# A change to a kernel

A Trainium2 kernel in raw Bass. Each change is traced through the code before it is run; then its result is given, and at the end why.

## The inputs

From the reference program:

~~~python
D_MODEL = 1024
BATCH = 1
SEQ = 256
DEPTH = 1
DEC_BATCH = 1
DEC_SEQ = 1024
PAST_LEN = 128
GRID_W = 64
NA_HEADS = 8
NA_HEAD_DIM = 64
NA_WIDTH = NA_HEADS * NA_HEAD_DIM
NA_KH_MAX = 8
NA_KW = 16
HG_HEADS = 4
HG_HEAD_DIM = 128
HG_WIDTH = HG_HEADS * HG_HEAD_DIM
HG_CHUNK = 64
N_EXPERTS = 16
EC_FACTOR = 2
D_FF = 2 * D_MODEL
IN_WIDTH = 3 * NA_WIDTH + 5 * HG_WIDTH + 2 * D_MODEL
ALPHA = (2 * DEPTH) ** 0.25
BETA = (8 * DEPTH) ** -0.25
LN_EPS = 1e-5
RMS_EPS = 1e-6
NEG_BIG = -1e30
F_MIN = 1e-30
kernel_name = 'hybrid_na_hgrn2_ec_encoder'
_drawn_inputs = setup_inputs
def setup_inputs(seed: int = 0) -> dict:
    key = jax.random.key(seed)
    ks = jax.random.split(key, 21)
    nrm = lambda k, shape, s: jax.random.normal(k, shape, jnp.float32) * s
    return {
        'x_prompt': nrm(ks[0], (BATCH, SEQ, D_MODEL), 1.0),
        'x_sample': nrm(ks[1], (DEC_BATCH, DEC_SEQ, D_MODEL), 1.0),
        'ln_in_g': 1.0 + nrm(ks[2], (D_MODEL,), 0.02),
        'ln_in_b': nrm(ks[3], (D_MODEL,), 0.02),
        'w_in': nrm(ks[4], (DEPTH, D_MODEL, IN_WIDTH), D_MODEL ** -0.5),
        'na_rpb': nrm(ks[5], (DEPTH, NA_HEADS, 2 * NA_KH_MAX - 1, 2 * NA_KW - 1), 0.1),
        'hg_lb_fwd': nrm(ks[6], (DEPTH, HG_WIDTH), 0.1),
        'hg_lb_bwd': nrm(ks[7], (DEPTH, HG_WIDTH), 0.1),
        'hg_norm_g': 1.0 + nrm(ks[8], (DEPTH, HG_WIDTH), 0.02),
        'w_branch_na': nrm(ks[9], (DEPTH, NA_WIDTH, D_MODEL), NA_WIDTH ** -0.5),
        'w_branch_hg': nrm(ks[10], (DEPTH, HG_WIDTH, D_MODEL), HG_WIDTH ** -0.5),
        'w_out': nrm(ks[11], (DEPTH, D_MODEL, D_MODEL), BETA * D_MODEL ** -0.5),
        'ln1_g': 1.0 + nrm(ks[12], (DEPTH, D_MODEL), 0.02),
        'ln1_b': nrm(ks[13], (DEPTH, D_MODEL), 0.02),
        'w_router': nrm(ks[14], (DEPTH, D_MODEL, N_EXPERTS), D_MODEL ** -0.5),
        'w_gate_e': nrm(ks[15], (DEPTH, N_EXPERTS, D_MODEL, D_FF), D_MODEL ** -0.5),
        'w_up_e': nrm(ks[16], (DEPTH, N_EXPERTS, D_MODEL, D_FF), D_MODEL ** -0.5),
        'w_down_e': nrm(ks[17], (DEPTH, N_EXPERTS, D_FF, D_MODEL), BETA * D_FF ** -0.5),
        'ln2_g': 1.0 + nrm(ks[18], (DEPTH, D_MODEL), 0.02),
        'ln2_b': nrm(ks[19], (DEPTH, D_MODEL), 0.02),
    }
def setup_inputs(seed=0):
    import zlib
    import numpy as np
    out = dict(_drawn_inputs(seed))
    spreads = {}
    factors = {'ln_in_b': 2.685,
     'na_rpb': 8.0,
     'hg_norm_g': 8.0,
     'ln1_g': 2.685,
     'ln2_g': 8.401,
     'ln2_b': 8.245,
     'ln1_b': 3.423}
    for name, (base, spread) in spreads.items():
        noise = np.random.default_rng([zlib.crc32(name.encode()), seed]).standard_normal(out[name].shape)
        drawn = base * np.exp(spread * noise) if base else spread * noise
        out[name] = __import__('jax').numpy.asarray(drawn.astype(out[name].dtype))
    for name, factor in factors.items():
        out[name] = (out[name] * factor).astype(out[name].dtype)
    return out
~~~

## The kernel

This version passes the check below. Parts that the changes do not touch are left out, as marked.

~~~python
import math
from contextlib import ExitStack
import concourse.bass as bass
from concourse import mybir
F32 = mybir.dt.float32
F32R = mybir.dt.float32r
I32 = mybir.dt.int32
U32 = mybir.dt.uint32
U8 = mybir.dt.uint8
ACT = mybir.ActivationFunctionType
ALU = mybir.AluOpType
AX = mybir.AxisListType
P = 128
D = 1024
KD = D // P
SEQS = ((0, 256), (256, 1024))
T = 1280
NT = T // P
GRID_W = 64
NA_HEADS, NA_DIM = 8, 64
KH, KW = 8, 16
HG_HEADS = 4
NAW = NA_HEADS * NA_DIM
HGW = HG_HEADS * P
IN_W = 3 * NAW + 5 * HGW + 2 * D
# ... lines 26 to 29 left out
CAPS = (2 * 256 // NE, 2 * 1024 // NE)
TOK = CAPS[0] + CAPS[1]
FF = 2 * D
# ... lines 33 to 37 left out
SLAB = 512
# ... lines 39 to 43 left out
        assert self.n in (0, self.per), (self.n, self.per)
# ... lines 45 to 48 left out
class Stage:
# ... lines 50 to 53 left out
    def sb(self, name, shape, dt=F32):
        return self.ctx.enter_context(self.nc.sbuf_tensor(f"{self.name}_{name}", shape, dt))
    def ps(self, name, shape, dt=F32):
        return self.ctx.enter_context(self.nc.psum_tensor(f"{self.name}_{name}", shape, dt))
# ... lines 58 to 72 left out
    last = max(lag for lag, _ in parts)
# ... lines 74 to 100 left out
FIRST_BLOCK = SEQS[0][1] // P
GRID_H = SEQS[1][1] // GRID_W
BLOCK_W = P // GRID_H
NBLOCK = GRID_W // BLOCK_W
NEAR = 5
NPROMPT = 6
assert GRID_H * BLOCK_W == P and KW == 2 * BLOCK_W and SEQS[1][0] == FIRST_BLOCK * P
def column_blocks(view):
    return view[:, SEQS[1][0]:T].rearrange("p (r b c) -> p b r c", r=GRID_H, c=BLOCK_W)
# ... lines 110 to 114 left out
def stage_front(nc, ident, x, g, b, xln, w_in, h, hT, qk, xs, ws, xT_hi, xT_lo, room, carry,
                stored, bias_on_pool, load_pair):
    NB, XB = len(stored), 3
# ... lines 118 to 132 left out
    assert ORDER[0] not in TURNED + HALVED and NT + 2 * LATE + 2 <= N and 2 * NT + 3 * (2 * NT - 1) < N
    with ExitStack() as ctx:
# ... lines 135 to 170 left out
        with nc.Block() as block:
            @block.sync
            def _(sp):
# ... lines 174 to 230 left out
                for i in range(NT - 2, N):
# ... lines 232 to 243 left out
                    if i == pair_at:
                        sp.wait_ge(mm_done, first[-2])
                        for m in range(slot[first[-2]] - NB, slot[first[-2]]):
                            sp.wait_ge(stored[m % NB], 16 * (m // NB + 1))
# ... lines 248 to 315 left out
            def _(act):
                def weight_hi(j, v):
# ... lines 318 to 320 left out
                    nc.scalar.activation(w_hi[j % 2][:, 4 * v:4 * v + 4, :], raw[:, v], ACT.Copy).then_inc(w_hi_done, 1)
# ... lines 322 to 326 left out
                def late_high(n):
# ... lines 328 to 330 left out
                    nc.scalar.activation(late_split[:, 0], late[:], ACT.Copy).then_inc(late_hi, 1)
# ... lines 332 to 337 left out
                def evict(i):
# ... lines 339 to 341 left out
                    if m >= NB:
                        act.wait_ge(stored[n], 16 * (m // NB))
                        if m - NB in high:
                            act.wait_ge(copied[(m - NB + 1) % NB], (m - NB + 1) // NB + 1)
                    src = acc[i % NB][:, 0:width(i)]
# ... lines 347 to 349 left out
                    else:
                        nc.scalar.activation(out[:, n, 0:width(i)], src, ACT.Copy).then_inc(copied[n], 1)
# ... lines 352 to 370 left out
            def _(dve):
# ... lines 372 to 393 left out
                def centre(t):
                    dve.wait_ge(var_ready, t + 1)
                    nc.vector.scalar_tensor_tensor(x_in[t % XB], x_in[t % XB], mv[:, t % 2, 0:1], g_all, ALU.subtract,
                                                   ALU.mult).then_inc(centred, 1)
# ... lines 398 to 412 left out
                def evict(i):
# ... lines 414 to 419 left out
                    if m >= NB:
                        dve.wait_ge(stored[n], 16 * (m // NB))
                    src = acc[i % NB][:, 0:width(i)]
# ... lines 423 to 426 left out
                    else:
                        nc.vector.tensor_copy(out[:, n, 0:width(i)], src).then_inc(copied[n], 1)
# ... lines 429 to 462 left out
SLOTS = 5
# ... lines 464 to 472 left out
def bias_tables(nc, rpb, padded, near, sb, steps, table, sems):
    zeroed, read, written, loaded, masked, stepped, near_written, near_loaded = sems
    W = 2 * GRID_W - 1
# ... lines 476 to 481 left out
    def on_pool(pool, wait_turn):
# ... lines 483 to 486 left out
        def load(head):
            pool.wait_ge(written, 16 * head + 16)
            for half in range(2):
                row = head * used + 1 - half
                src = bass.AP(padded, offset=row * GRID_W * W + GRID_W - 1,
                              ap=[[W - 1, GRID_W], [GRID_W * W, NPROMPT], [1, GRID_W]])
                pool.dma_start(prompt[half * GRID_W:(half + 1) * GRID_W, head], src).then_inc(loaded, 16)
        def spread_near(c):
            pool.dma_start(near.ap()[c].rearrange("x n c -> n x c"), steps[0:n_rows, :, BLOCK_W - 1 - c:2 * BLOCK_W - 1 - c])\
                .then_inc(near_written, 16)
        def load_near(r):
            top = min(max(r - KH // 2, 0), GRID_H - KH)
            src = bass.AP(near, offset=(top - r + KH - 1) * BLOCK_W,
                          ap=[[NEAR * n_rows * BLOCK_W, BLOCK_W], [per * BLOCK_W, NEAR * NA_HEADS], [1, KH * BLOCK_W]])
            to = sample[r * BLOCK_W:(r + 1) * BLOCK_W, :, :, top:top + KH].rearrange("p x h r c -> p (x h) (r c)")
            pool.dma_start(to, src).then_inc(near_loaded, 16)
        nc.gpsimd.memset(sb[0:n_rows, :], 0.0).then_inc(zeroed, 1)
        nc.gpsimd.memset(steps[0:n_rows], -NEG_BIG).then_inc(zeroed, 1)
        nc.gpsimd.memset(table[:, 0:SAMPLE_BIAS], -NEG_BIG).then_inc(zeroed, 1)
# ... lines 506 to 508 left out
        nc.gpsimd.tensor_scalar(sb[0:n_rows, :], sb[0:n_rows, :], -1.0, None, ALU.mult).then_inc(zeroed, 1)
        pool.wait_ge(zeroed, 4)
        wide = 2 * BLOCK_W - 1
        for x, (low, high) in enumerate(((0, wide), (BLOCK_W - 1, wide), (0, wide), (0, BLOCK_W - 1), (0, wide))):
            begin = at + (0, 0, BLOCK_W, 2 * BLOCK_W, 2 * BLOCK_W)[x]
            nc.gpsimd.tensor_copy(steps[0:n_rows, x, low:high], sb[0:n_rows, begin + low:begin + high]).then_inc(stepped, 1)
        pool.wait_ge(stepped, NEAR)
        for c in range(BLOCK_W):
            spread_near(c)
        for head in range(NA_HEADS):
            wait_turn(head)
            spread(head)
            if head == 0:
                pool.wait_ge(near_written, 16 * BLOCK_W)
# ... lines 523 to 534 left out
            pool.wait_ge(masked, n)
            nc.gpsimd.affine_select(out=rows[:, :, KW:], in_=rows[:, :, KW:], compare_op=ALU.is_gt, fill=-NEG_BIG,
                                    base=KW // 2 - KW, pattern=[[0, NA_HEADS * NPROMPT], [-1, at]],
                                    channel_multiplier=1).then_inc(masked, 1)
            n += 1
            pool.wait_ge(masked, n)
    return on_pool
def load_heads_of(sp, qk, hp, q, k_hi, k_lo, done):
    for u in range(2):
        head = slice((2 * hp + u) * NA_DIM, (2 * hp + u + 1) * NA_DIM)
        sp.dma_start(q[:, u, :].bitcast(F32), qk[0, :, head, :].rearrange("v d t -> d v t")).then_inc(done, 16)
# ... lines 546 to 570 stand in the diff
        t_ps = [s.ps(f"t{m}", [P, BANK]) for m in range(TBANKS)]
        o_ps = s.ps("o", [P, BANK])
        loaded, v_in = s.sems("loaded", 2), s.sems("v_in", 2)
        qk_done, biased, exp_done, inverted, normed = (s.sem(n) for n in ("qk_done", "biased", "exp", "inverted", "normed"))
        p_turned, p_copied, pv_done, o_copied = (s.sem(n) for n in ("p_turned", "p_copied", "pv_done", "o_copied"))
        q_grouped = s.sem("q_grouped")
        def queries_of(hp, u, t):
            return q[hp % 2][:, u, t * P:(t + 1) * P] if t < FIRST_BLOCK else \
                q_blocks[:, hp % 2, u, (t - FIRST_BLOCK) * P:(t - FIRST_BLOCK + 1) * P]
        def keys_of(view, near):
            return view[:, 0:FIRST_BLOCK * P] if near is None else column_blocks(view)[:, near]
        def key_tiles(near):
            return list(range(FIRST_BLOCK)) if near is None else list(range(FIRST_BLOCK + near.start, FIRST_BLOCK + near.stop))
        def count_of(g):
            return len(key_tiles(items[g][3])) * P
        def as_keys(flat, near):
            return flat if near is None else flat.rearrange("p (b n) -> p b n", n=P)
        s.clear_ended()
        with nc.Block() as block:
            @block.sync
            def _(sp):
                def load_qk(hp):
                    w = hp % 2
                    load_heads_of(sp, qk, hp, q[w], k_hi[w], k_lo[w], loaded[w])
                def load_v(hp):
                    cols = slice(COL_V + hp * P, COL_V + (hp + 1) * P)
                    sp.dma_start(v[:, hp % 2, 0:FIRST_BLOCK], h[0:FIRST_BLOCK * P, cols].rearrange("(t p) c -> p t c", p=P))\
                      .then_inc(v_in[hp % 2], 16)
                    grid = h[FIRST_BLOCK * P:T, cols].rearrange("(r b c) n -> b r c n", r=GRID_H, c=BLOCK_W)
# ... lines 600 to 606 stand in the diff
                load_v(1)
                for hp in range(2, NA_HEADS // 2):
                    sp.wait_ge(pv_done, (hp - 1) * PAIRS)
                    load_qk(hp)
                    load_v(hp)
                    store(hp - 2)
                load_filler(sp)
                sp.wait_ge(qk_done, (NA_HEADS // 2 - 1) * N)
                load_first_head(sp)
                for hp in range(NA_HEADS // 2 - 2, NA_HEADS // 2):
                    store(hp)
            @block.gpsimd
            def _(pool):
                for hp in range(NA_HEADS // 2):
                    w = hp % 2
                    if hp == 0:
                        pool.wait_ge(pair_in, 16 * 6)
# ... lines 624 to 627 left out
                    for u in range(2):
                        nc.gpsimd.tensor_copy(q_blocks[:, w, u].rearrange("p (b r c) -> p b r c", r=GRID_H, c=BLOCK_W),
                                              column_blocks(q[w][:, u])).then_inc(q_grouped, 1)
            @block.tensor
            def _(pe):
                def scores(g):
                    hp, u, t, near, _ = items[g]
                    w = hp % 2
                    if g == 0:
                        pe.wait_ge(pair_in, 16 * 6)
                    if g % N == 0 and hp >= 1:
                        pe.wait_ge(loaded[w], 16 * 6 * ((hp + 1) // 2))
                    if g >= SBANKS:
                        pe.wait_ge(biased, g - SBANKS + 1)
                    if t == FIRST_BLOCK:
                        pe.wait_ge(q_grouped, 2 * hp + u + 1)
                    to = s_ps[g % SBANKS][:, 0:count_of(g)]
                    q_t = queries_of(hp, u, t)
                    nc.tensor.matmul(to, q_t, keys_of(k_hi[w][:, u], near), start=True, stop=False)
                    nc.tensor.matmul(to, q_t, keys_of(k_lo[w][:, u], near), start=False, stop=True).then_inc(qk_done, 1)
                def turn(g):
                    pe.wait_ge(normed, g + 1)
                    if g >= TBANKS:
                        pe.wait_ge(p_copied, g - TBANKS + 1)
                    for c in range(0, count_of(g), P):
                        last = nc.tensor.transpose(t_ps[g % TBANKS][:, c:c + P], sc[:, g % SLOTS, c:c + P], ident[:])
                    last.then_inc(p_turned, 1)
                def values(i):
                    hp, _, _, near, _ = items[2 * i]
                    w = hp % 2
# ... lines 658 to 671 stand in the diff
                    for u in range(2):
                        if j < G // 2:
# ... lines 674 to 681 stand in the diff
                    hp, u, t, near, at = items[g]
                    n, count = g % SLOTS, count_of(g)
                    dve.wait_ge(qk_done, g + 1)
                    if g >= SLOTS:
                        dve.wait_ge(p_turned, g - SLOTS + 1)
                    head = 2 * hp + u
                    if near is None:
                        table_of = prompt_bias[:, head, at:at + count // GRID_W, :].rearrange("p n c -> p (n c)")
                    else:
                        table_of = sample_bias[:, at, head].rearrange("p x r c -> p x (r c)")
                    nc.vector.tensor_tensor_reduce(
                        as_keys(sc[:, n, 0:count], near), as_keys(s_ps[g % SBANKS][:, 0:count], near), table_of,
                        1.0, -NEG_BIG, ALU.add, ALU.min, nmax[:, n:n + 1]).then_inc(biased, 1)
                def invert(i):
                    dve.wait_ge(exp_done, 2 * i + 2)
                    both = slice(2 * i % SLOTS, 2 * i % SLOTS + 2)
                    nc.vector.reciprocal(inv[:, both], total[:, both]).then_inc(inverted, 1)
                def norm(g):
                    n, count = g % SLOTS, count_of(g)
# ... lines 701 to 725 stand in the diff
                    if j < G // 2:
                        bias(2 * j + 1)
                    if 1 <= j < G // 2 + 1:
                        norm(2 * j - 1)
            @block.scalar
            def _(act):
                def exp(g):
                    count, n = count_of(g), g % SLOTS
                    act.wait_ge(biased, g + 1)
                    nc.scalar.activation(sc[:, n, 0:count], sc[:, n, 0:count], ACT.Exp, bias=nmax[:, n:n + 1], scale=-1.0,
                                         accum_out=total[:, n:n + 1]).then_inc(exp_done, 1)
                def copy_p(g):
# ... lines 738 to 744 stand in the diff
                        copy_p(g - 4)
                    if g < G:
                        exp(g)
LEVELS = int(math.log2(P))
HALF = P // 2
GATHERED = LEVELS - 1
CHUNK_GROUPS = [(a, min(4, NT - a)) for a in range(0, NT, 4)]
PAIR_GROUPS = [(a, NT // 2) for a in range(0, NT, NT // 2)]
TAIL = 4
FIRST_HALVES = 8
HALVES_AT = {"pairs": (1, 2, 2, 2, 2, 2, 1, 1), "turned": 1, "added": 2}
def stage_recurrence(nc, ident, h, hT, xs, ws, lb, lb_in, o, room, carry, filling, o_stored,
                     head_in, aT_stored, load_first_weights):
    assert all(first % P == 0 and tokens % P == 0 for first, tokens in SEQS)
    starts = {first // P for first, _ in SEQS}
    ends = {(first + tokens) // P - 1 for first, tokens in SEQS}
    NG, PG = len(CHUNK_GROUPS), len(PAIR_GROUPS)
    ENTRIES = 1 + LEVELS
    STAGES = 1 + LEVELS
    WS, NR, NB = 3, 3, 3
    GC = NT // PG
    PAIRW = GC * HALF
# ... lines 767 to 772 left out
    with ExitStack() as ctx:
        s = Stage(nc, ctx, "hg")
        k = [carry[:, 0:2 * T].rearrange("p (d t) -> p d t", d=2), s.sb("k", [P, 2, T])[:]]
        qT = [carry[:, 2 * T:3 * T], room[:, 5 * T + SLAB:6 * T + SLAB]]
        v = [carry[:, 3 * T:4 * T].rearrange("p (c t) -> p c t", c=NT), s.sb("v", [P, NT, P])[:]]
        f = s.sb("f", [P, 2, T])
        F = [room[:, 0:2 * T].rearrange("p (d t) -> p d t", d=2), s.sb("F", [P, 2, T])[:]]
        blocks_of = [T >> n for n in range(1, LEVELS + 1)]
        spans = s.sb("spans", [P, 2 * sum(blocks_of)])
        W = s.sb("W", [P, WS, 2, T])
        kiT = room[:, 2 * T:4 * T].rearrange("p (d c t) -> p d c t", d=2, c=NT)
        S = s.sb("S", [P, 2, NT, P])
        A = room[:, 4 * T:5 * T]
        near = s.sb("near", [P, PG, PAIRW])
# ... lines 787 to 791 left out
        fout = [room[:, 5 * T:5 * T + SLAB], s.sb("fout", [P, SLAB])[:]]
# ... lines 793 to 796 left out
        (iota_done, q_done, z_opened, f_scaled, k_scaled, f_done, q_up, k_up, span_up, summed, k_taken, q_taken, l_mm, a_opened,
         a_done, a_placed, ki_turned, ki_copied, ds_mm, s_made, o_mm, o_copied, chain, lb_ready) = (s.sem(n) for n in (
# ... lines 799 to 841 left out
        with nc.Block() as block:
            @block.sync
            def _(sp):
# ... lines 845 to 870 left out
                def store_head(hd):
                    sp.wait_ge(o_copied, (hd + 1) * NG)
# ... lines 873 to 906 left out
            def _(pool):
                for w in range(2):
                    pool.wait_ge(aT_stored[w], 16 * (NA_HEADS // 4))
                nc.gpsimd.iota(rows_i, pattern=[[0, PAIRW]], base=0, channel_multiplier=1).then_inc(iota_done, 1)
                for side in range(2):
                    mine = slice(side * HALF, (side + 1) * HALF)
                    pool.wait_ge(iota_done, side + 1)
# ... lines 914 to 916 left out
            def _(pe):
# ... lines 918 to 940 left out
                def head(hd, w):
                    def wait_bank(e, g):
# ... lines 943 to 945 left out
                        entry, side = divmod(before, PG)
                        p, e = divmod(entry, ENTRIES)
                        if e == 0:
                            pe.wait_ge(a_opened, p * PG + side + 1)
                        elif e <= GATHERED:
                            pe.wait_ge(a_done, (p * GATHERED + e - 1) * PG + side + 1)
                        else:
                            pe.wait_ge(a_placed, p * (PG + 1) + side + 1)
# ... lines 954 to 972 left out
                    def turn_keys(n):
# ... lines 974 to 976 left out
                        if n < NR:
                            if hd >= 1:
                                pe.wait_ge(o_copied, (hd - 1) * NG + n + 1)
# ... lines 980 to 1019 left out
            def _(act):
                taken = [2]
                def evict(count):
                    while taken[0] < count:
# ... lines 1024 to 1028 left out
                        nc.scalar.activation(fout[i % 2], f_acc[i % 2][:], ACT.Copy).then_inc(f_copied, 1)
                act.wait_ge(chain, 1)
                nc.scalar.activation(lb_e[:], lb_e[:], ACT.Exp).then_inc(lb_ready, 1)
                def gates(p, w):
# ... lines 1033 to 1037 left out
                    for d in range(2):
                        nc.scalar.activation(f[:, d], k[w][:, d], ACT.Sigmoid)
                        nc.scalar.activation(k[w][:, d], k[w][:, d], ACT.Sigmoid, scale=-1.0).then_inc(z_opened, 1)
                    act.wait_ge(q_in[w], 16 * (p // 2) + 16)
                    nc.scalar.activation(qT[w], qT[w], ACT.Silu).then_inc(q_done, 1)
                def scale_gates(p, w, d):
# ... lines 1044 to 1047 left out
                    nc.scalar.activation(f[:, d], f[:, d], ACT.Identity, bias=least, scale=one_less).then_inc(f_scaled, 1)
                    nc.scalar.activation(k[w][:, d], k[w][:, d], ACT.Copy, scale=one_less).then_inc(k_scaled, 1)
                def take_level(hd, n):
# ... lines 1051 to 1058 left out
                    nc.scalar.activation(in_blocks(W[:, slot(hd, e), 1], m), turns(k[hd % 2], m, FWD), ACT.Copy).then_inc(k_taken, 1)
                    act.wait_ge(q_up, hd * STAGES + n + 1)
                    nc.scalar.activation(in_blocks(W[:, slot(hd, e), 0], m), turns(F[hd % 2], m, BWD), ACT.Copy).then_inc(q_taken, 1)
# ... lines 1062 to 1237 left out
SAMPLE_ROWS, PROMPT_ROW = 32 + NE, 64
# ... lines 1239 to 1247 left out
def pick(nc, n, row, best, at, first_col):
    r, op = divmod(n, 3)
    assert r not in JOINT_ROUNDS or row.shape[0] == AFF_ROWS
    lanes, cols = slice(0, row.shape[0]), slice(first_col + 8 * r, first_col + 8 * r + 8)
# ... lines 1252 to 1256 left out
def stage_mix_out(nc, ident, h, aT, o, norm_g, w_na, w_hg, w_out, xln, g, b, w_router, x1, y, affT, best, found_at,
# ... lines 1258 to 1264 left out
    with ExitStack() as ctx:
# ... lines 1266 to 1272 left out
        nmax, total, inv = (s.sb(n, [P, 1]) for n in ("nmax", "total", "inv"))
# ... lines 1274 to 1292 left out
        spare = s.sb("spare", [P, D])
# ... lines 1294 to 1365 left out
        with nc.Block() as block:
# ... lines 1367 to 1602 left out
            def _(act):
# ... lines 1604 to 1638 left out
                def scale(t):
# ... lines 1640 to 1992 left out
COLS = D // HALVES
STRIP = D // QUADS
PER = 2
KPARTS = KD // PER
INS, DOWNS = 2 * HALVES * KPARTS, NFT // PER
# ... lines 1998 to 2002 left out
OVER_MIX, GAP = 4, 16768
NORM_BUFS = 3
CENTRE_SLOTS = [11, 18, 20, 22, 27, 34, 42, 44, 46, 52, 55, 59, 62, 66]
SCALE_SLOTS = [12, 18, 20, 24, 29, 36, 42, 44, 48, 54, 57, 61, 63, 66]
def load_piece(sp, ring, w_ready, w_gate, w_up, w_down, g):
    e, n = divmod(g, PIECES)
    if n < INS:
        half, r = divmod(n, SESSION)
        kind, part = divmod(r, KPARTS)
        src, row, col = (w_gate, w_up)[kind], e * D + part * PER * P, half * D
    else:
        src, row, col = w_down, e * FF + (n - INS) * PER * P, 0
    sp.dma_start(ring[g % RAW][:].rearrange("p (k n) -> p k n", n=D),
                 src[row:row + PER * P, col:col + D].rearrange("(k p) n -> p k n", p=P)).then_inc(w_ready[g % RAW], 16)
def stage_experts(nc, ident, x1, w_gate, w_up, w_down, affT, best, at, gates, picks, gates4, picks4, y, raw, low, between,
                  w_ready, norm_g, norm_b, out):
    CP, CS = CAPS
# ... lines 2020 to 2025 left out
    with ExitStack() as ctx:
# ... lines 2027 to 2045 left out
        pair = s.sb("pair", [SAMPLE_ROWS, 2, CS])
# ... lines 2047 to 2072 left out
        def norm_rows(j):
            u, lanes = j % NORM_BUFS, slice(0, CP if j in (NT + 1, NT + 3) else P)
# ... lines 2075 to 2091 left out
        with nc.Block() as block:
# ... lines 2093 to 2103 left out
            def _(pool):
# ... lines 2105 to 2138 left out
                def take_mean(j):
                    u, lanes, _ = norm_rows(j)
# ... lines 2141 to 2145 left out
                def take_rstd(j):
                    u, lanes, _ = norm_rows(j)
# ... lines 2148 to 2412 left out
            def _(act):
                def split(g):
# ... lines 2415 to 2417 left out
                    for k in range(PER):
                        cols = slice(k * D, (k + 1) * D)
                        nc.scalar.activation(high[:, g % HI, cols], raw[g % RAW][:, cols], ACT.Copy).then_inc(hi_done, 1)
                def x_high(e, j):
# ... lines 2422 to 2424 left out
                    nc.scalar.activation(x_part(j, 0), blocks(x_turned(e, j), 4), ACT.Copy).then_inc(x_hi_done, 1)
# ... lines 2426 to 2443 left out
                def hidden_high(e, c):
# ... lines 2445 to 2447 left out
                    nc.scalar.activation(hdn[:, 4 * c:4 * c + 4, 0:CS], blocks(hidden_turned(c), 4), ACT.Copy).then_inc(hid_hi_done, 1)
                def copy_hidden_prompt(e, half):
# ... lines 2450 to 2452 left out
                    nc.scalar.activation(hdn_p[:, half * KD:(half + 1) * KD, :].rearrange("p k c -> p (k c)"),
                                         hidden_p_turned(half)[:, 0:KD * CP], ACT.Copy).then_inc(hdn_p_done, 1)
                def copy_strips():
                    act.wait_ge(prompt_mm, SESSIONS * NE)
                    nc.scalar.activation(strips[:], strip_ps[:, 0, :], ACT.Copy).then_inc(strip_copied, 1)
                def total_of(j):
                    u, lanes, x = norm_rows(j)
# ... lines 2460 to 2464 left out
                def squares_of(j):
                    u, lanes, x = norm_rows(j)
# ... lines 2467 to 2469 left out
                    nc.scalar.activation(squares[lanes], x, ACT.Square, bias=minus_mean[lanes, u:u + 1],
                                         accum_out=square_sum[lanes, u:u + 1]).then_inc(squared, 1)
# ... lines 2472 to 2510 left out
            def _(dve):
# ... lines 2512 to 2522 left out
                def hidden(e, half):
                    n = 2 * e + half
                    dve.wait_ge(sample_mm, PIECES * e + SESSION * (half + 1))
                    for x in range(HALVES):
                        dve.wait_ge(silu_done, 2 * n + x + 1)
                        nc.vector.tensor_tensor(hid[:, x], up_ps[x][:], hid[:, x], ALU.mult).then_inc(hid_done, 1)
                def hidden_prompt(e, half):
                    dve.wait_ge(silu_p_done, 2 * e + half + 1)
                    nc.vector.tensor_tensor(hid_p[:], strip_ps[:, 1, :], hid_p[:], ALU.mult).then_inc(hid_p_done, 1)
# ... lines 2532 to 2536 left out
                def centre_tile(j):
                    u, lanes, x = norm_rows(j)
# ... lines 2539 to 2543 left out
                def scale_tile(j):
                    u, lanes, x = norm_rows(j)
# ... lines 2546 to 2549 left out
                def add_rows(half, n, count):
# ... lines 2551 to 2553 left out
                    rows, cols, lanes = (rows_p, rows_s)[n], slice(half * COLS, (half + 1) * COLS), slice(0, CAPS[n])
# ... lines 2555 to 2558 left out
                    nc.vector.scalar_tensor_tensor(rows[:, cols], (gate_ps, down_ps)[n][half][lanes, :], gates[n][:, LAST:NE],
                                                   rows[:, cols], ALU.mult, ALU.add).then_inc(row_added, 1)
                    dve.wait_ge(row_added, count + 1)
                    nc.vector.bn_stats(row_stats[lanes, n, half, :], rows[:, cols]).then_inc(row_measured, 1)
                def gather_stats(n):
                    lanes = slice(0, CAPS[n])
                    dve.wait_ge(row_measured, 2 * n + 2)
                    nc.vector.bn_aggr(row_mv[lanes, n], row_stats[lanes, n]).then_inc(row_mv_ready, 1)
                def centre_rows(n):
                    rows, lanes = (rows_p, rows_s)[n], slice(0, CAPS[n])
                    dve.wait_ge(row_mv_ready, 2)
                    nc.vector.scalar_tensor_tensor(rows[:], rows[:], row_mv[lanes, n, 0:1], g_all[lanes], ALU.subtract,
                                                   ALU.mult).then_inc(row_centred, 1)
                def scale_rows(n):
                    rows, lanes = (rows_p, rows_s)[n], slice(0, CAPS[n])
# ... lines 2574 to 2577 left out
                def weigh_prompt(e):
# ... lines 2579 to 2581 left out
                    nc.vector.tensor_scalar(out_p[:], strip_ps[:, 0, :], gates4[:, e:e + 1], None, ALU.mult).then_inc(out_read, 1)
                def weigh(e):
                    dve.wait_ge(sample_mm, PIECES * (e + 1))
                    for x in range(HALVES):
                        nc.vector.tensor_scalar(out_s[:, x * COLS:(x + 1) * COLS], down_ps[x][:], gates[1][:, e:e + 1], None,
                                                ALU.mult).then_inc(out_read, 1)
                def find_prompt():
                    nc.vector.tensor_copy(at_f[prompt, :], at[prompt, joint_cols]).then_inc(found, 1)
                    for j in range(QUADS):
                        nc.vector.tensor_scalar(at_4[prompt, j, :], at[prompt, joint_cols], float(D // STRIP), float(j),
                                                ALU.mult, ALU.add).then_inc(found, 1)
# ... lines 2593 to 2601 left out
                def list_sample():
                    dve.wait_ge(chosen, PICKS - EARLY_PICKS)
                    nc.vector.tensor_copy(pair[0:NE, 0, :], best[0:NE, CP:TOK]).then_inc(paired, 1)
# ... lines 2605 to 2608 left out
                    nc.vector.tensor_copy(pair[last_half, 0, :], best[last_half, back]).then_inc(paired, 1)
# ... lines 2610 to 2624 left out
                nc.vector.memset(pair[:], 0.0).then_inc(cleared, 1)
# ... lines 2626 to 2682 left out
def build(nc, x, ln_in_g, ln_in_b, w_in, rpb, lb_fwd, lb_bwd, norm_g, w_na, w_hg, w_out, ln1_g, ln1_b, w_router,
          w_gate, w_up, w_down, ln2_g, ln2_b, out):
    def scratch(name, shape):
        return nc.dram_tensor(name, shape, F32).ap()
    xln, h, aT, o = scratch("xln", [T, D]), scratch("h", [T, IN_W]), scratch("aT", [NAW, T]), scratch("o", [T, HGW])
    x1, y = scratch("x1", [T, D]), scratch("y", [T, D])
    qk = scratch("qk", [2, 2, NAW, T])
    hT, xs, ws = scratch("hT", [3 * HGW, T]), scratch("xs", [NT, P, 2, KD, P]), scratch("ws", [len(LATER), KD, P, 2, SLAB])
    padded = nc.dram_tensor("padded", [NA_HEADS * (NPROMPT + 1), GRID_W, 2 * GRID_W - 1], F32)
    near = nc.dram_tensor("near", [BLOCK_W, NEAR, NA_HEADS * (2 * KH - 1), BLOCK_W], F32)
    with ExitStack() as ctx:
        ctx.callback(nc.all_engine_barrier)
        ctx.callback(lambda: nc.clear_and_free_semaphores(Stage.ended))
        s = Stage(nc, ctx, "main")
        Stage.ended = []
        ident = s.sb("ident", [P, P])
        stage_consts(nc, ident)
        ctx.enter_context(nc.sbuf_tensor("side_pad", [P, 24], F32, side="right"))
        routing, mix = ctx.enter_context(ExitStack()), ctx.enter_context(ExitStack())
# ... lines 2702 to 2707 stand in the diff
            pairs = bias.enter_context(ExitStack())
            carry = pairs.enter_context(nc.sbuf_tensor("carry", [P, 2 * KD * SLAB], F32R, side="right"))
            pair, pair_in = carry[:, 0:6 * T].rearrange("p (n u t) -> p n u t", n=3, u=2), b.sem("pair_in")
            pair = [pair[:, n] for n in range(3)]
            with ExitStack() as front:
                f = Stage(nc, front, "front")
                xT_hi, xT_lo = f.sb("xT_hi", [P, KD, T], F32R), f.sb("xT_lo", [P, KD, T], F32R)
                wide = f.sb("wide", [NA_HEADS * (2 * KH - 1), 2 * GRID_W - 1])
                steps = f.sb("steps", [NA_HEADS * (2 * KH - 1), NEAR, 2 * BLOCK_W - 1])
                on_pool = bias_tables(nc, rpb, padded, near, wide, steps, table, f.sems("table", 8))
                h_stored = b.sems("h_stored", 4)
                h_stores = stage_front(nc, ident, x, ln_in_g, ln_in_b, xln, w_in, h, hT, qk, xs, ws, xT_hi, xT_lo,
                            table[:], carry[:], h_stored, on_pool,
                            lambda sp: load_heads_of(sp, qk, 0, *pair, pair_in))
            fw, fx = b.sb("fw", [P, KRING, 2, SLAB], F32R), b.sb("fx", [P, 2, 2, KD, P], F32R)
# ... lines 2723 to 2727 left out
            def load_filler(sp):
                for i in range(2):
                    sp.dma_start(fx[:, i].bitcast(F32), xs[i]).then_inc(fx_in[i], 16)
                for n in range(KRING):
                    sp.dma_start(fw[:, n].bitcast(F32), ws[n // KD, n % KD]).then_inc(fw_in[n], 16)
            lb, lb_in = b.sb("lb", [P, 8, HG_HEADS])[:, 0:2], b.sem("lb_in")
            head_in, aT_stored = b.sems("head_in", 3), b.sems("aT_stored", 2)
            def load_first_head(sp):
                with nc.allow_non_contiguous_dma(reason="512 lower bounds, one per partition and head"):
                    for d, src in enumerate((lb_fwd, lb_bwd)):
                        sp.dma_start(lb[:, d, :], src.rearrange("(h p) -> p h", p=P)).then_inc(lb_in, 16)
                k, q, v = (wroom[:, n * T:m * T] for n, m in ((0, 2), (2, 3), (3, 4)))
                for d in range(2):
                    sp.dma_start(k[:, d * T:(d + 1) * T], hT[(d + 1) * HGW:(d + 1) * HGW + P, :]).then_inc(head_in[0], 16)
# ... lines 2742 to 2748 stand in the diff
            mix.enter_context(nc.sbuf_tensor("wroom_held", [P, SLOTS * D], F32, side="right"))
            w_in_room = [nc.alloc_semaphore(f"mo_w_ready{n}") for n in range(SLOTS)]
            def load_first_weights(sp, n):
                src = (w_na, w_hg)[n * P // NAW]
                sp.dma_start(wroom[:, n * D:(n + 1) * D], src[n * P % NAW:n * P % NAW + P, :]).then_inc(w_in_room[n], 16)
            stage_recurrence(nc, ident, h, hT, xs, ws, lb, lb_in, o, table[:],
                             wroom[:], filling, o_stored, head_in, aT_stored, load_first_weights)
        gates = [s.sb(f"gates{n}", [CAPS[n], NE]) for n in range(2)]
        picks = [s.sb(f"picks{n}", [CAPS[n], NE + 1], U32) for n in range(2)]
        gates4, picks4 = s.sb("gates4", [P, NE]), s.sb("picks4", [P, NE], U32)
        affT = s.sb("affT", [AFF_ROWS, AFF_COLS])
        with ExitStack() as experts:
            m = Stage(nc, experts, "pieces")
            w_ready = m.sems("w_ready", RAW)
            with ExitStack() as shared:
                def piece(n):
                    return shared.enter_context(nc.sbuf_tensor(f"pieces_raw{n}", [P, PER * D], F32))
                shared.enter_context(nc.sbuf_tensor("pieces_head", [P, 16], F32))
                ring = [piece(n) for n in range(OVER_MIX)]
                shared.enter_context(nc.sbuf_tensor("pieces_gap", [P, GAP], F32))
# ... lines 2769 to 2772 left out
            stage_mix_out(nc, ident, h, aT, o, norm_g, w_na, w_hg, w_out, xln, ln1_g, ln1_b, w_router, x1, y, affT, best, at,
# ... lines 2774 to 2782 left out
            stage_experts(nc, ident, x1, w_gate, w_up, w_down, affT, best, at, gates, picks, gates4, picks4, y, ring, low,
# ... lines 2784 to 2807 left out
~~~

## The check

Each version is built for the chip and then run in the instruction-level simulator with its race detector on. The run must end, and the outputs must be finite and agree with the reference within bounds. A version can fail by a data race, a semaphore race, a deadlock, NaN or inf, wrong values, a read of memory that it has not written, or a refusal by the build. The simulator fills memory that was never written with NaN and refuses most reads of bytes that still belong to an earlier tile.

## Change 1, to the kernel above

~~~diff
--- before.py
+++ after.py
@@ -546,25 +546,26 @@
         for half, k in enumerate((k_hi, k_lo)):
             sp.dma_start(k[:, u, :].bitcast(F32), qk[1, half, head, :].unsqueeze(1).to_broadcast([NA_DIM, 2, T]))\
               .then_inc(done, 16)
-def stage_attention(nc, ident, h, qk, table, aT, pair, pair_in, h_stored, h_stores, stored, load_filler, load_first_head):
+def stage_attention(nc, ident, h, qk, table, aT, pair, spare, pair_in, h_stored, h_stores, stored, load_filler, load_first_head):
     tiles = attention_tiles()
     PAIRS = len(tiles)
     N = 2 * PAIRS
     items = [(hp, u) + tile for hp in range(NA_HEADS // 2) for tile in tiles for u in range(2)]
     G = len(items)
     MAXK = 3 * P
-    SLOTS, PSLOTS = 6, 4
+    SLOTS, PSLOTS, BATCH = 6, 6, 2
     SBANKS, TBANKS = 4, 3
     BANK = 512
     sample_bias, prompt_bias = bias_views(table)
-    assert NA_DIM * 2 == P
+    assert NA_DIM * 2 == P and FIRST_BLOCK % BATCH == 0 and NBLOCK % BATCH == 0
     with ExitStack() as ctx:
         s = Stage(nc, ctx, "na")
         q, k_hi, k_lo = ([pair[n], s.sb(name, [P, 2, T], F32R)] for n, name in enumerate(("q", "k_hi", "k_lo")))
         q_blocks = s.sb("q_blocks", [P, 2, 2, NBLOCK * P], F32R)
         v = s.sb("v", [P, 2, NT, P])
         sc = s.sb("sc", [P, SLOTS, MAXK])
-        pT = s.sb("pT", [P, PSLOTS, MAXK])
+        pT_own = s.sb("pT", [P, PSLOTS - 1, MAXK])
+        pT = [*(pT_own[:, n] for n in range(PSLOTS - 1)), spare]
         nmax, total, inv = (s.sb(name, [P, SLOTS]) for name in ("nmax", "total", "inv"))
         out = s.sb("out", [P, 2, T])
         s_ps = [s.ps(f"s{m}", [P, BANK]) for m in range(SBANKS)]
@@ -600,7 +601,7 @@
                     for b in range(NBLOCK):
                         sp.dma_start(v[:, hp % 2, FIRST_BLOCK + b], grid[b]).then_inc(v_in[hp % 2], 16)
                 def store(hp):
-                    sp.wait_ge(o_copied, (hp + 1) * PAIRS)
+                    sp.wait_ge(o_copied, (hp + 1) * PAIRS // BATCH)
                     sp.dma_start(aT[hp * P:(hp + 1) * P, :], out[:, hp % 2]).then_inc(stored[hp % 2], 16)
                 load_v(0)
                 load_qk(1)
@@ -658,14 +659,14 @@
                     pe.wait_ge(p_copied, 2 * i + 2)
                     if i % PAIRS == 0:
                         pe.wait_ge(v_in[w], 16 * (NBLOCK + 1) * (hp // 2 + 1))
-                    if i >= 1:
-                        pe.wait_ge(o_copied, i)
+                    if i % BATCH == 0 and i >= BATCH:
+                        pe.wait_ge(o_copied, i // BATCH)
                     at = key_tiles(near)
                     for n, kt in enumerate(at):
                         for u in range(2):
                             lanes = slice(u * NA_DIM, (u + 1) * NA_DIM)
-                            last = nc.tensor.matmul(o_ps[lanes, 0:P], v[:, w, kt, lanes],
-                                                    pT[:, (2 * i + u) % PSLOTS, n * P:(n + 1) * P],
+                            last = nc.tensor.matmul(o_ps[lanes, i % BATCH * P:(i % BATCH + 1) * P], v[:, w, kt, lanes],
+                                                    pT[(2 * i + u) % PSLOTS][:, n * P:(n + 1) * P],
                                                     start=(n == 0), stop=(n == len(at) - 1))
                     last.then_inc(pv_done, 1)
                 for j in range(G // 2 + 3):
@@ -674,8 +675,9 @@
                             scores(2 * j + u)
                         if 2 <= j < G // 2 + 2:
                             turn(2 * (j - 2) + u)
-                    if j >= 3:
-                        values(j - 3)
+                    if j >= 4 and j % BATCH == 0:
+                        for i in range(j - 4, j - 4 + BATCH):
+                            values(i)
             @block.vector
             def _(dve):
                 def bias(g):
@@ -701,25 +703,26 @@
                     dve.wait_ge(inverted, g // 2 + 1)
                     nc.vector.tensor_scalar(sc[:, n, 0:count], sc[:, n, 0:count], inv[:, n:n + 1], None, ALU.mult)\
                       .then_inc(normed, 1)
-                def copy_o(i):
+                def copy_both(i):
                     hp, _, t, near, _ = items[2 * i]
-                    dve.wait_ge(pv_done, i + 1)
+                    dve.wait_ge(pv_done, i + BATCH)
                     if i == 0:
                         for sem, count in zip(h_stored, h_stores):
                             dve.wait_ge(sem, count)
                     if i % PAIRS == 0 and hp >= 2:
                         dve.wait_ge(stored[hp % 2], 16 * (hp // 2))
-                    src = o_ps[:, 0:P]
+                    src = o_ps[:, 0:BATCH * P]
                     if near is None:
-                        nc.vector.tensor_copy(out[:, hp % 2, t * P:(t + 1) * P], src).then_inc(o_copied, 1)
+                        nc.vector.tensor_copy(out[:, hp % 2, t * P:(t + BATCH) * P], src).then_inc(o_copied, 1)
                     else:
-                        nc.vector.tensor_copy(column_blocks(out[:, hp % 2])[:, t - FIRST_BLOCK],
-                                              src.rearrange("p (r c) -> p r c", c=BLOCK_W)).then_inc(o_copied, 1)
+                        b = t - FIRST_BLOCK
+                        nc.vector.tensor_copy(column_blocks(out[:, hp % 2])[:, b:b + BATCH],
+                                              src.rearrange("p (b r c) -> p b r c", b=BATCH, c=BLOCK_W)).then_inc(o_copied, 1)
                 for j in range(G // 2 + 4):
                     if j < G // 2:
                         bias(2 * j)
-                    if j >= 4:
-                        copy_o(j - 4)
+                    if j >= 5 and j % BATCH == 1:
+                        copy_both(j - 5)
                     if 1 <= j < G // 2 + 1:
                         invert(j - 1)
                         norm(2 * j - 2)
@@ -738,7 +741,7 @@
                     act.wait_ge(p_turned, g + 1)
                     if g >= PSLOTS:
                         act.wait_ge(pv_done, (g - PSLOTS) // 2 + 1)
-                    nc.scalar.activation(pT[:, g % PSLOTS, 0:count_of(g)], t_ps[g % TBANKS][:, 0:count_of(g)], ACT.Copy)\
+                    nc.scalar.activation(pT[g % PSLOTS][:, 0:count_of(g)], t_ps[g % TBANKS][:, 0:count_of(g)], ACT.Copy)\
                       .then_inc(p_copied, 1)
                 for g in range(G + 4):
                     if g >= 4:
@@ -2702,6 +2705,9 @@
         with ExitStack() as bias:
             b = Stage(nc, bias, "bias")
             table = b.sb("table", [P, TABLE])
+            with ExitStack() as behind_pair:
+                spare = behind_pair.enter_context(nc.sbuf_tensor("spare", [P, 3 * P], F32, side="right"))
+            assert 3 * P <= 2 * KD * SLAB - 6 * T
             with ExitStack() as under:
                 under.enter_context(nc.sbuf_tensor("under_route", [P, 2 * TOK], F32, side="right"))
                 wroom = under.enter_context(nc.sbuf_tensor("wroom", [P, SLOTS * D], F32, side="right"))
@@ -2742,7 +2748,7 @@
                 sp.dma_start(q, hT[0:P, :]).then_inc(head_in[1], 16)
                 sp.dma_start(v.rearrange("p (c t) -> p c t", c=NT), h[:, COL_I:COL_I + P].rearrange("(t p) c -> p t c", p=P))\
                   .then_inc(head_in[2], 16)
-            stage_attention(nc, ident, h, qk, table, aT, pair, pair_in, h_stored, h_stores, aT_stored, load_filler, load_first_head)
+            stage_attention(nc, ident, h, qk, table, aT, pair, spare[:], pair_in, h_stored, h_stores, aT_stored, load_filler, load_first_head)
             pairs.close()
             best, at = (routing.enter_context(nc.sbuf_tensor(f"route_{n}", [AFF_ROWS, TOK], dt, side="right"))
                         for n, dt in (("best", F32), ("at", U32)))
~~~

### Trace

1. The diff, in order.
   - `stage_attention` takes a new `spare`. `PSLOTS` goes from 4 to 6 and `BATCH = 2` is new. `pT` becomes a list of five own slots `[P, 384]` plus `spare`.
   - `store` waits for `o_copied` in units of batches.
   - `values` waits for `o_copied` once per two tiles and writes columns `i % BATCH * P` of the single bank `o_ps`. PE calls it for two tiles on even j from 4.
   - `copy_o` becomes `copy_both`, which moves 256 columns on odd j from 5.
   - `copy_p` writes through the list.
   - `build` allocates `spare` (`[P, 3 * P]`, right side), closes that scope at once, and asserts that it fits behind the pair. The call passes `spare[:]`.

2. Constants. GRID_H = 1024/64 = 16, BLOCK_W = 8, NBLOCK = 8, FIRST_BLOCK = 2. `attention_tiles` is not printed. Ten query tiles (2 prompt and 8 sample, as the `v` loads and `q_blocks` show) give PAIRS = 10, N = 20, G = 80, G//2 = 40. Both halves of the new assert hold (2 % 2, 8 % 2).

3. Do the batch loops cover every tile? PE runs j = 0..42. j = 4 gives values 0 and 1, j = 20 gives 16 and 17, and j = 42 gives 38 and 39. DVE runs j = 0..43. j = 5 gives `copy_both(0)` and j = 43 gives `copy_both(38)`: 20 increments of `o_copied`. `store` needs 5, 10, 15 and 20, so the counts agree. The reuse wait for `stored` tests `i % PAIRS == 0`, which is met by the even values 10, 20 and 30.

4. Is `o_ps` protected? `values(2)` waits for `o_copied` ≥ 1, which is the copy of tiles 0 and 1. `values(3)` has no wait of its own but follows on the same queue, and the Trainium skill's TensorE page says that matmuls complete in program order. `copy_both(0)` waits for `pv_done` ≥ 2, so no matmul is in the bank during the read.

5. Does `start` of tile 1 spoil tile 0 in that bank? The PSUM page says that the flag clears bits, not data, over the bank and the written quadrants. Tile 0's group is complete by then, so its finished data stays. The two `u` groups open together lie on lanes 0–63 and 64–127, which are different quadrants. Harmless.

6. Can the new order deadlock?
   - At PE j = 4, `values(1)` needs `p_copied` ≥ 4. `copy_p(3)` needs `p_turned` 4, from j = 3, and sits behind `exp(6)`, which needs `bias(6)` of DVE j = 3.
   - At PE j = 6, `turn(9)` needs `p_copied` 7. `copy_p(6)` needs `pv_done` 1, from j = 4. `turn(8)` needs `norm(8)` in DVE j = 5, behind `copy_both(0)`, whose `pv_done` 2 also came at j = 4.
   - In general, `turn(2j-3)` needs `copy_p(2j-6)`, hence `pv_done` ≥ j−5. Before the values of iteration j, at least j−4 are done. For even j, `values(j-3)` needs `copy_p(2j-5)`, again `pv_done` ≥ j−5.
   - In the tail, `copy_both(38)` waits for `pv_done` 40, supplied at PE j = 42. No cycle appears.

7. Is a `pT` slot overwritten early by `copy_p` itself? `copy_p(11)` reuses slot 5 of g = 5 and waits for `pv_done` ≥ (11−6)//2+1 = 3, so `values(2)`, which reads g = 4 and 5, is over. Good for the engines named.

8. Shapes of `copy_both`. For the prompt, t = 0 writes `out[..., 0:256]`. For samples, `column_blocks(out)[:, b:b+2]` is `p b r c` = [128, 2, 16, 8], against `src` with 256 = 2·16·8. Both sides are F32, PSUM to SBUF on VectorE, one PSUM input. Legal.

9. Where does `spare` lie? It is taken first on the right side and released, then `under_route` and `wroom` are taken at the same top and released, and then `carry` at the same top. With `top` the right edge below `side_pad`:
   - `spare`: 384 × 4 = 1536 B, [top−1536, top).
   - `under_route`: TOK = 32 + 128 = 160, so 320 × 4 = 1280 B, [top−1280, top).
   - `wroom`: SLOTS × D = 5 × 1024 elements, 20480 B, [top−21760, top−1280).
   - `carry`: 8192 elements, 32768 B, [top−32768, top).

10. Does `spare` miss the pair? The pair uses carry elements 0..7679. `spare` starts at element 8192 − 384 = 7808. It does, and the assert 384 ≤ 512 says the same.

11. Does `spare` miss `wroom`? `wroom` ends at top−1280, while `spare` begins at top−1536. The two share 256 B per partition: `wroom` columns 5056..5119 are `spare` columns 0..63. The assert compares only with `carry`, so this overlap passes the build.

12. Is `wroom` written while `spare` is live? Inside attention's sync block come `sp.wait_ge(qk_done, (NA_HEADS // 2 - 1) * N)`, that is 60, and then `load_first_head(sp)`. It takes `v` as `wroom[:, n * T:m * T]` with (3, 4), columns 3840..5119, and a `dma_start` fills all of it. Columns 5056..5119 are included.

13. Who uses slot 5 after `qk_done` reaches 60? That value comes from `scores(59)`, at PE j = 29.
   - g = 59 has 59 % 6 = 5. It is turned at j = 31, copied into `spare` by ScalarE after that, and read by `values(29)` at j = 32.
   - g = 65, 71 and 77 follow in the same slot. Each copy writes columns 0..255 at least, and each first matmul reads `pT[5][:, 0:128]`, both containing columns 0..63.

14. Does any wait order the DMA with those? SP waits only for `qk_done` 60, plus whatever earlier waits stand before it. The last of those is `store(1)`, at `o_copied` ≥ 10, which is tile 19. ScalarE's `copy_p` waits for `p_turned` and `pv_done`, and PE's `values` for `p_copied`, `v_in` and `o_copied`. None of them waits for `head_in[2]`, the increment of this load. So DMA writes and ScalarE writes or PE reads of the same 256 B are unordered. The old wait of 60 was enough for the pair, whose last user is hp = 2's scores and query grouping, but it says nothing about the uses of `pT` after it.

15. Consequences. Probabilities of 64 queries could be replaced by `h` values, or the recurrence's first `v` (last 64 columns of its last chunk) could be replaced by probabilities from g = 77. Both are later symptoms of the same overlap.

16. Forecast. The batching counts, PSUM reuse and slot reuse hold. The overlap of `spare` with the tail of `wroom` is fixed by the allocation sizes, and the unordered pair exists on every schedule, so the race detector should report it before output values are compared. A data race is expected.

Verdict before the run: it fails with a data race (chance of passing: 5 in 100).

### Result

The version failed with a data race.

~~~text
RaceCondition: Single-core race (core 0)
WRITE(wroom) without proper synchronization with prior op READ(spare) which is PE instruction #2736, but this WRITE is only synchronized with PE instructions through #2721. The current op is SDMA packets on HWDGE queue of SP (qSPDynamicHW) engines 0,1,2,3,4,5,6,7,8,9,10,11,12,13,14,15 (#316 on engine 0).
Prior Instruction I-4682 :  PE Matmult out=[dt.float32@na_o_set+32768:[[512, 64], [1, 128]]] in=[dt.float32@spare_set:[[384, 128], [1, 128]], dt.float32@na_v_set+704:[[2560, 128], [1, 64]]] start_tensor_calc=True stop_tensor_calc=False tile_size=(128, 64) tile_position=(0, 64) 
Current Instruction I-4024 :  SP DMACopy out=[dt.float32@wroom_set+3840:[[5120, 128], [128, 10], [1, 128]]] in=[dt.float32@h_set+3072:[[6144, 128], [786432, 10], [1, 128]]] queue=qSPDynamicHW mode=Copy oob_is_err=True cce_op=AluOpType.bypass single_packet=False ant_dge_precooked=True  update:S[bias_head_in2]+=16
~~~

## Trying a fix

Steps 11 to 14 found it: I-4024 is the first head's `v` load (`wroom` column 3840 on), and PE #2736 fits `values(26)` reading slot 5. Waiting for `qk_done` 60 cannot cover it; `v` needs `pv_done` 39, after tile 38, the last `spare` user.

~~~diff
--- before.py
+++ after.py
@@ -614,5 +614,5 @@
                 load_filler(sp)
                 sp.wait_ge(qk_done, (NA_HEADS // 2 - 1) * N)
-                load_first_head(sp)
+                load_first_head(sp, lambda: sp.wait_ge(pv_done, G // 2 - 1))
                 for hp in range(NA_HEADS // 2 - 2, NA_HEADS // 2):
                     store(hp)
@@ -2739,5 +2739,5 @@
             lb, lb_in = b.sb("lb", [P, 8, HG_HEADS])[:, 0:2], b.sem("lb_in")
             head_in, aT_stored = b.sems("head_in", 3), b.sems("aT_stored", 2)
-            def load_first_head(sp):
+            def load_first_head(sp, before_v):
                 with nc.allow_non_contiguous_dma(reason="512 lower bounds, one per partition and head"):
                     for d, src in enumerate((lb_fwd, lb_bwd)):
@@ -2747,4 +2747,5 @@
                     sp.dma_start(k[:, d * T:(d + 1) * T], hT[(d + 1) * HGW:(d + 1) * HGW + P, :]).then_inc(head_in[0], 16)
                 sp.dma_start(q, hT[0:P, :]).then_inc(head_in[1], 16)
+                before_v()
                 sp.dma_start(v.rearrange("p (c t) -> p c t", c=NT), h[:, COL_I:COL_I + P].rearrange("(t p) c -> p t c", p=P))\
                   .then_inc(head_in[2], 16)
~~~

`pv_done` 39 follows the reads of g = 77, and those follow ScalarE's copies into `spare`. The other loads keep their wait. `store(2)` now queues behind it, but PE and DVE need only earlier stores to reach tile 38, so no cycle arises. No space is added. A later fault in left-out recurrence lines remains possible, though the layout of `wroom` is unchanged. Chance of passing: 87 in 100.

The patched version passed the check.

The run confirms that holding the `v` load until `pv_done` 39 leaves no race and no deadlock here; the patched version was not run on a chip. The patch cures the fault, though the bytes stay shared. It gives up the early load of nine `v` chunks outside `spare`, and `store(2)` queues later. The assert still compares only with `carry`. "fits `values(26)`" assumes block order in the left-out `attention_tiles`.

## Why change 1 failed

The deciding rule, from code and message, is that a write must be ordered after the last use, read or write, of the old contents of the bytes it overwrites. In the passing kernel `qk_done` 60 did so: the pair behind `wroom` is last used for hp = 2, and `pT` had memory of its own. A chip could give wrong values too: the load's DMA runs apart from PE and ScalarE, and no semaphore ordered them in the failing version (not run on a chip).

The trace in hindsight. Steps 9 to 14 decided it; their byte ranges and columns recount.

Step 3 is incomplete in "which is met by the even values 10, 20 and 30": the condition also has `hp >= 2`, so the `stored` wait runs at 20 and 30 only.

Step 4 is wrong that `values(3)` "has no wait of its own": it has none for `o_copied`, but it still waits for `p_copied` 8. Its conclusion about `o_ps` stands, since `values(3)` follows the `o_copied` wait of `values(2)` on the same queue.

Step 13 starts its list at g = 59 and omits g = 53, whose read in `values(26)`, at j = 30, also follows `scores(59)`. Step 2's ten tiles and step 13's "columns 0..255 at least" rest on the left-out `attention_tiles`.

The patched version passed with the overlap kept and the load ordered, so no second fault showed behind it.

To carry over. When a buffer is placed in freed space that other scopes also reuse, add up its byte range against every other tensor taken from the same edge, and check that each write there is ordered after the last use, read or write, of the bytes it overwrites.
